# A change to a kernel

A Trainium2 kernel in raw Bass. Each change is traced through the code before it is run; then its result is given, and at the end why.

## The inputs

From the reference program:

~~~python
D_MODEL = 1024
BATCH = 1
SEQ = 256
DEPTH = 1
PLE_DIM = 256
EPS = 1e-6
GDN_HEADS = 8
GDN_DK = 128
GDN_DV = 128
GDN_CONV = 4
GDN_CHUNK = 64
GDN_QK = GDN_HEADS * GDN_DK
GDN_V = GDN_HEADS * GDN_DV
FOX_HEADS = 16
FOX_HD = 64
FOX_W = FOX_HEADS * FOX_HD
FOX_QBLOCK = 128
N_EXPERTS = 64
TOP_K = 8
D_EXPERT = 256
D_SHARED = 256
ROUTED_SCALE = 2.5
MOE_TOKEN_BLOCK = 128
IN_SPLITS = (2 * GDN_QK + GDN_V, GDN_V, GDN_HEADS, GDN_HEADS, 3 * FOX_W, FOX_HEADS, 2 * D_MODEL)
D_IN = 2 * GDN_QK + 2 * GDN_V + 2 * GDN_HEADS + 3 * FOX_W + FOX_HEADS + 2 * D_MODEL
kernel_name = 'hybrid_gdn_fox_moe_block'
_drawn_inputs = setup_inputs
def setup_inputs(seed: int = 0) -> dict:
    key = jax.random.key(seed)
    ks = jax.random.split(key, 32)
    f32 = jnp.float32
    L = DEPTH
    def nrm(k, shape, fan_in):
        return jax.random.normal(k, shape, f32) * (fan_in ** -0.5)
    def gain(k, shape):
        return 1.0 + 0.05 * jax.random.normal(k, shape, f32)
    dt = jnp.exp(jax.random.uniform(ks[5], (L, GDN_HEADS), f32, math.log(1e-3), math.log(0.1)))
    return {
        'x': jax.random.normal(ks[0], (BATCH, SEQ, D_MODEL), f32),
        'p': jax.random.normal(ks[1], (DEPTH, BATCH, SEQ, PLE_DIM), f32),
        'norm_mix': gain(ks[2], (L, D_MODEL)),
        'w_in': nrm(ks[3], (L, D_MODEL, D_IN), D_MODEL),
        'conv_w': nrm(ks[4], (L, GDN_CONV, 2 * GDN_QK + GDN_V), GDN_CONV),
        'a_log': jnp.log(jax.random.uniform(ks[6], (L, GDN_HEADS), f32, 1.0, 16.0)),
        'dt_bias': dt + jnp.log(-jnp.expm1(-dt)),
        'gdn_norm': gain(ks[7], (L, GDN_DV)),
        'fox_f_bias': 3.0 + 0.5 * jax.random.normal(ks[8], (L, FOX_HEADS), f32),
        'q_norm': gain(ks[9], (L, FOX_HD)),
        'k_norm': gain(ks[10], (L, FOX_HD)),
        'w_branch_gdn': nrm(ks[11], (L, GDN_V, D_MODEL), GDN_V),
        'w_branch_fox': nrm(ks[12], (L, FOX_W, D_MODEL), FOX_W),
        'w_out': nrm(ks[13], (L, D_MODEL, D_MODEL), D_MODEL),
        'norm_ffn': gain(ks[14], (L, D_MODEL)),
        'w_router': nrm(ks[15], (L, D_MODEL, N_EXPERTS), D_MODEL),
        'router_bias': 0.01 * jax.random.normal(ks[16], (L, N_EXPERTS), f32),
        'we_gate': nrm(ks[17], (L, N_EXPERTS, D_MODEL, D_EXPERT), D_MODEL),
        'we_up': nrm(ks[18], (L, N_EXPERTS, D_MODEL, D_EXPERT), D_MODEL),
        'we_down': nrm(ks[19], (L, N_EXPERTS, D_EXPERT, D_MODEL), D_EXPERT),
        'ws_gate': nrm(ks[20], (L, D_MODEL, D_SHARED), D_MODEL),
        'ws_up': nrm(ks[21], (L, D_MODEL, D_SHARED), D_MODEL),
        'ws_down': nrm(ks[22], (L, D_SHARED, D_MODEL), D_SHARED),
        'w_ple': nrm(ks[23], (L, PLE_DIM, D_MODEL), PLE_DIM),
        'ple_norm': gain(ks[24], (L, D_MODEL)),
        'ple_gate_norm': gain(ks[25], (L, D_MODEL)),
        'w_ple_gate': nrm(ks[26], (L, D_MODEL, D_MODEL), D_MODEL),
    }
def setup_inputs(seed=0):
    import zlib
    import numpy as np
    out = dict(_drawn_inputs(seed))
    spreads = {}
    factors = {'ple_norm': 3.012, 'ple_gate_norm': 7.603}
    for name, (base, spread) in spreads.items():
        noise = np.random.default_rng([zlib.crc32(name.encode()), seed]).standard_normal(out[name].shape)
        drawn = base * np.exp(spread * noise) if base else spread * noise
        out[name] = jnp.asarray(drawn.astype(out[name].dtype))
    for name, factor in factors.items():
        out[name] = (out[name] * factor).astype(out[name].dtype)
    return out
~~~

## The kernel

This version passes the check below. Parts that the changes do not touch are left out, as marked.

~~~python
from contextlib import ExitStack
import concourse.bass as bass
from concourse import mybir
P = 128
F32 = mybir.dt.float32
BF16 = mybir.dt.bfloat16
ALU = mybir.AluOpType
ACT = mybir.ActivationFunctionType
AX = mybir.AxisListType
S, D = 256, 1024
NT = S // P
KC = D // P
GH, DK = 8, 128
FH, FD = 16, 64
NE, TOPK, DE = 64, 8, 256
ROUTED_SCALE = 2.5
EPS = 1e-6
BLK = 32
# ... lines 19 to 21 left out
WT = 512
A_SLOTS = 3
CAP = 32
PAIRS = NE // 2
EW = KC * DE
PAIR_WORDS = 6 * EW
LOOKAHEAD = 4
SLOTS = 3
TURNS = tuple(len(range(i, PAIRS, SLOTS)) for i in range(SLOTS))
R_CONV, R_NPG, R_GDN, R_QN, R_KN, R_ALL = 0, 96, 104, 105, 106, 107
R_NMIX = 112
def bc(ap, axis, n):
    v = ap.unsqueeze(axis)
    shape = list(v.shape)
    shape[axis] = n
    return v.to_broadcast(shape)
# ... lines 38 to 51 left out
LAST_BANKS = (1, 2, 3, 4, 5, 6, 7, 0)
def bank_fills():
# ... lines 54 to 84 left out
            g += [(f"s.{2 * i + 4}", HEAD_BANKS), (f"s.{2 * i + 5}", HEAD_BANKS)]
        g += [(f"pv.{i}", HEAD_BANKS)]
    g += [(f"yf.{q}", PAIR_BANKS) for q in "ACBD"]
    g += [(f"pT2.{n}", HEAD_BANKS) for n in range(NT)]
# ... lines 89 to 96 stand in the diff
        i = turn.get(banks, 0)
        turn[banks] = i + 1
        b = banks[i % len(banks)]
        at[name] = (b, opened[b])
        opened[b] += 1
    return at, opened
def program(nc, x, p, norm_mix, w_in, conv_w, a_log, dt_bias, gdn_norm, fox_f_bias, q_norm, k_norm,
# ... lines 104 to 106 left out
    with ctx:
        def sb(name, shape, dt=F32):
            return ctx.enter_context(nc.sbuf_tensor(name, shape, dt))
        def sem(name):
            return ctx.enter_context(nc.semaphore(name))
        bank = [ctx.enter_context(nc.psum_tensor(f"bank{i}", [P, 512], F32)) for i in range(8)]
        h = sb("h", [P, NT, D])
        actT = sb("actT", [P, KC, S])
        ident = sb("ident", [P, P])
# ... lines 116 to 124 left out
        NX = NE + LOOKAHEAD
        posx = sb("posx", [P, NT, NX])
        gparts = sb("gparts", [P, NT, NX, 3], BF16)
        iota = sb("iota", [P, CAP])
        onehot = sb("onehot", [P, NT * 2 * CAP], BF16)
        own_gate = sb("own_gate", [P, 12])
        gpart = sb("gpart", [P, 12])
        identb = sb("identb", [P, P], BF16)
# ... lines 133 to 135 left out
        passes = sb("passes", [P, 3], mybir.dt.int32)
        gslot = sb("gslot", [P, 1])
# ... lines 138 to 141 left out
        def stats(n):
            lo = stat_used[0]
# ... lines 144 to 148 left out
        def at(lo, n):
            assert lo + n <= A_WORDS
            return arena[:, lo:lo + n]
# ... lines 152 to 156 left out
        def prob(lo, n=16):
# ... lines 158 to 193 left out
        d_in = [r[:, 4 * EW:6 * EW].rearrange("p (e w) -> p e w", e=2) for r in ering]
        D0, D1, D2 = (lo + 4 * EW for lo in pair_at)
        B0 = 3 * PAIR_WORDS
        hparts = at(B0, 3072).bitcast(BF16).rearrange("p (k n c) -> p k n c", k=3, n=NT)
        ngain = at(B0 + 2048, D)
        e_t = at(B0 + 3072, 2048).rearrange("p (n c) -> p n c", n=NT)
        xg = at(B0 + 5120, D).rearrange("p (c s) -> p c s", c=KC)
        y = at(B0 + 6144, D)
        wple = at(B0 + 5120, 2048).rearrange("p (c d) -> p c d", c=2)
        p_t = at(B0 + 7168, 512).rearrange("p (n c) -> p n c", n=NT)
        pT = at(B0 + 7680, 512).rearrange("p (c t) -> p c t", c=2)
# ... lines 205 to 220 stand in the diff
        GC = KC // 2
        GBLOCKS = ((0, 0, 0, WT), (0, 1, WT, D), (1, 1, WT, D), (1, 0, 0, S), (1, 0, S, WT))
        gb00, gb01 = wpg[0][:, :, 0:WT], wpg[0][:, :, WT:D]
        gb10, gb11 = wpg[1][:, :, 0:WT], wpg[1][:, :, WT:D]
# ... lines 225 to 247 left out
        drained = [sem(f"drained{i}") for i in range(8)]
# ... lines 249 to 268 left out
        mixed = sem("mixed")
        h_ready = sem("h_ready")
        sig_ready = sem("sig_ready")
        gates_ready = sem("gates_ready")
# ... lines 273 to 283 stand in the diff
        onehot_ready = sem("onehot_ready")
        xa_filled, xb_filled = sem("xa_filled"), sem("xb_filled")
        xa_ready, xb_ready = sem("xa_ready"), sem("xb_ready")
        place_filled, place_ready = sem("place_filled"), sem("place_ready")
        pgu_filled, psilu, phid_ready = sem("pgu_filled"), sem("psilu"), sem("phid_ready")
        phidT_filled, phidT_ready = sem("phidT_filled"), sem("phidT_ready")
        y_filled = [sem("y0_filled"), sem("y1_filled")]
        y_ready = [sem("y0_ready"), sem("y1_ready")]
        y_high, y_rest, y_mid, y_split = (sem(q) for q in ("y_high", "y_rest", "y_mid", "y_split"))
        last_spread = sem("last_spread")
        spread_made, place_half, iota_moved, gate_mask = (sem(q) for q in ("spread_made", "place_half", "iota_moved", "gate_mask"))
        added = sem("added")
        wpg_loaded = [sem(f"wpg{i}_loaded") for i in range(2)]
        rows_opened, h_placed = sem("rows_opened"), sem("h_placed")
# ... lines 298 to 305 left out
        place, opened = placed(bank_fills())
        def ps(name):
            return bank[place[name][0]]
        def wait_filled(eng, name):
            b, turn = place[name]
            eng.wait_ge(filled[b], turn + 1)
        def wait_drained(eng, name):
            b, turn = place[name]
            eng.wait_ge(drained[b], turn + 1)
# ... lines 315 to 330 left out
        def result(p, n, j):
            dst, lo = ((zs, 0), (merge, 0), (merge, D), (mix, 0), (mixf, 0))[p]
# ... lines 333 to 359 left out
        routerT = at(B0 + 7680, S)
# ... lines 361 to 365 left out
        sg = smallw[:, 0:NT * NE].rearrange("p (n e) -> p n e", n=NT)
        sel = smallw[:, NT * NE:2 * NT * NE].rearrange("p (n e) -> p n e", n=NT)
        gates = gbT[:, 0:NT * NE].rearrange("p (n e) -> p n e", n=NT)
        chosen = gbT[:, NT * NE:2 * NT * NE].rearrange("p (n e) -> p n e", n=NT)
        top = sb("top", [P, NT, 8])
        gsum = sb("gsum", [P, NT, 2])
        e_ss, e_ri = stats(2 * NT), stats(NT)
        @block.sync
        def _(sp):
# ... lines 375 to 439 left out
            def load_gate(s, pick):
                sp.dma_start(gu_in[s][:, 0], we_gate[0, pick].rearrange("e (q c) f -> q e (c f)", c=KC)).then_inc(gate_loaded[s], 16)
            def load_up(s, pick):
                sp.dma_start(gu_in[s][:, 1], we_up[0, pick].rearrange("e (q c) f -> q e (c f)", c=KC)).then_inc(up_loaded[s], 16)
# ... lines 444 to 446 left out
            def load_down(s, pick):
                sp.dma_start(d_in[s], we_down[0, pick].rearrange("e (q c) d -> q e (c d)", c=2)).then_inc(d_loaded[s], 16)
            def load_pair(s, pick, done):
                sp.wait_ge(pgate_filled, done)
                load_gate(s, pick)
                sp.wait_ge(pgu_filled, done)
                load_up(s, pick)
                sp.wait_ge(y_filled[1], done)
                load_down(s, pick)
# ... lines 456 to 460 left out
            sp.dma_start(ngain, norm_ffn.to_broadcast([P, D])).then_inc(ngain_loaded, 16)
# ... lines 462 to 464 left out
            sp.dma_start(sgw, ws_gate[0].rearrange("(q c) f -> q c f", c=KC)).then_inc(sgw_loaded, 16)
            load_gate_up(1, slice(2, 4))
            sp.wait_ge(half_filled, 3 * WO_ + 3)
            sp.wait_ge(t_made, 4 * WO_ + 4)
            load_up(2, slice(4, 6))
            wait_filled(sp, "wo.B")
            load_down(2, slice(4, 6))
# ... lines 472 to 487 stand in the diff
                load_pair(i % SLOTS, slice(2 * i, 2 * i + 2), i - SLOTS + 1)
            sp.wait_ge(passes_ready, 1)
            np_sp = sp.value_load(passes[0:1, 0:1], min_val=1, max_val=P // CAP)
            with sp.If(np_sp > 1):
                with sp.Fori(1, np_sp) as r:
# ... lines 493 to 497 left out
            sp.wait_ge(pgu_filled, sp.value_load(passes[0:1, 2:3], min_val=PAIRS - 2, max_val=PAIRS * (P // CAP) - 2))
            for j in range(2):
                sp.dma_start(wpg[j], w_ple_gate[0].rearrange("(c q) n -> q c n", q=P)[:, HC * j:HC * j + HC, :]).then_inc(wpg_loaded[j], 16)
            for i, (n, _, lo, hi) in enumerate(GBLOCKS):
                sp.wait_ge(out_ready, i + 1)
                sp.dma_start(out[0, n * P:(n + 1) * P, lo:hi], gt[:, n, lo:hi]).then_inc(out_stored, 16)
# ... lines 504 to 508 left out
            def seq(ins):
                steps[0] += 1
                ins.then_inc(pool_step, 1)
                pool.wait_ge(pool_step, steps[0])
# ... lines 513 to 577 left out
        def _(act):
            a = nc.scalar
            steps = [0]
            def seq(ins):
                steps[0] += 1
                ins.then_inc(act_step, 1)
                act.wait_ge(act_step, steps[0])
# ... lines 585 to 663 left out
            for j in range(2):
                lo = slice(0, 2 * BLK)
# ... lines 666 to 741 left out
            def normed_columns(n):
                for j in range(2):
                    drain(f"hT.{n}.{j}", actT[:, 4 * j:4 * j + 4, n * P:n * P + P])
            def first_part(n):
                act.wait_ge(xn_ready, NT + 2 * n + 2)
                a.activation(hparts[:, 0, n, :], hn[:, n, :], ACT.Copy).then_inc(first_parts, 1)
# ... lines 748 to 754 left out
            drain("routerT", routerT, cols_used=S)
            drain("router", sg[:, :, :], ACT.Sigmoid, cols_used=P)
            def place_rows(n):
                for j in range(2):
# ... lines 759 to 781 stand in the diff
                act.wait_ge(phidT_filled, t)
                a.activation(hidT, bank[7][:, 0:DE].rearrange("p (c t) -> p c t", c=2), ACT.Copy).then_inc(phidT_ready, 1)
# ... lines 784 to 800 stand in the diff
                    act.wait_ge(hsum_right, n + 1)
                    a.activation(hn[:, n, :], hsum[:, n, :], ACT.Square, accum_out=ss_x[2][:, n:n + 1]).then_inc(sumsq, 1)
                for i, (dst, b) in enumerate(((g1, 4), (g5, 6))):
                    act.wait_ge(pg_filled, (1, 3)[i])
                    a.activation(dst, bank[b][:, :], ACT.Copy).then_inc(gkept, 1)
                act.wait_ge(rinv_made, 3 * NT)
                for i, (n, _, lo, hi) in enumerate(GBLOCKS):
                    act.wait_ge(gjoined, (1, 3, 5, 6, 7)[i])
                    a.activation(gt[:, n, lo:hi], gt[:, n, lo:hi], ACT.Sigmoid, scale=rinv_x[2][:, n:n + 1]).then_inc(sg_ready, 1)
# ... lines 810 to 817 left out
        def _(pe):
            t = nc.tensor
            def open_bank(name):
                b, turn = place[name]
                if turn > 0:
                    pe.wait_ge(drained[b], turn)
                return bank[b]
            def close(ins, name):
                ins.then_inc(filled[place[name][0]], 1)
# ... lines 827 to 931 left out
            for c2 in range(12):
# ... lines 933 to 959 left out
                if c2 == 2:
# ... lines 961 to 963 left out
                    for k, m in enumerate((tri, ones)):
                        for n in range(NT):
                            lo = 48 * k + 24 * n
# ... lines 967 to 1164 left out
                    wait_drained(pe, f"hT.{n}.{j}")
            pe.wait_ge(router_loaded, 32)
            o = open_bank("routerT")
            for c in range(HC):
# ... lines 1169 to 1221 stand in the diff
                    for c in range(4):
                        for n in range(NT):
                            for k in range(3):
                                ins = t.matmul(bank[5 + half][:, c * P + n * 2 * CAP:c * P + (n + 1) * 2 * CAP], hparts[:, k, n, (4 * half + c) * P:(4 * half + c + 1) * P],
                                               onehot[:, n * 2 * CAP:(n + 1) * 2 * CAP], start=(k == 0), stop=(k == 2))
                    ins.then_inc(s, 1)
            def places(e2):
                t.transpose(bank[7][:, DE:DE + CAP * 2].bitcast(BF16), onehot[:, :], identb[:, :])
                t.matmul(bank[7][:, 400:412], onehot[:, :], gparts[:, :, e2, :], start=True, stop=True).then_inc(place_filled, 1)
            def add_parts(s):
# ... lines 1232 to 1237 left out
                ins.then_inc(added, 1)
            def add_whole():
                for j in range(2):
                    for n in range(NT):
                        hp = slice(2 * CAP * n, 2 * CAP * n + 2 * CAP)
                        ins = t.matmul(bank[2 * n + j][:, :], spread_last[hp, :], y[hp, WT * j:WT * j + WT],
# ... lines 1244 to 1261 stand in the diff
                    for c in range(KC):
                        for i in range(2 * NT):
# ... lines 1264 to 1290 stand in the diff
                        pe.wait_ge(xa_ready, before + 2)
                    for c in range(2):
                        for i in range(2 * NT):
                            ins = t.matmul(bank[4 + j][i * CAP:i * CAP + CAP, :], hidT[:, c, i * CAP:i * CAP + CAP],
                                           d_in[s][:, i % 2, c * D + WT * j:c * D + WT * j + WT], start=(c == 0), stop=(c == 1))
                    ins.then_inc(y_filled[j], 1)
            def triples(r, lo, hi):
                with pe.Fori(lo, hi) as k:
                    for i in range(1, SLOTS + 1):
# ... lines 1300 to 1313 stand in the diff
            shared_down(1)
            triples(0, 4, PAIRS // SLOTS)
# ... lines 1316 to 1324 stand in the diff
                        t.matmul(bank[2 * n + j][:, :], spread_last[hp, :], y[hp, WT * j:WT * j + WT],
                                 start=False, stop=True, skip_group_check=True).then_inc(added, 1)
                for n in range(NT):
                    pe.wait_ge(hsum_left, n + 1)
                    pe.wait_ge(hsum_right, n + 1)
                    for j in range(2):
                        for c in range(4):
                            ins = t.transpose(bank[2 * n + j][:, c * P:c * P + P], hsum[:, n, (4 * j + c) * P:(4 * j + c + 1) * P], ident[:, :])
                        ins.then_inc(hidT_filled, 1)
# ... lines 1334 to 1356 left out
                pe.wait_ge(hT_ready, 2 * NT)
                for half in range(2):
                    gate_product(bank[half][:, 0:S], actT[:, GC:KC, P:S], gdif[:, :, half * S:half * S + S])
            with pe.If(np_pe < 2):
# ... lines 1361 to 1367 stand in the diff
                    places(slice(0, 2))
                    first_pair(r)
                    triples(r, 0, PAIRS // SLOTS)
                    last_pair(r)
                finish(np_pe)
        @block.vector
        def _(dve):
# ... lines 1375 to 1380 left out
            def seq(ins):
                dve.wait_ge(dve_step, step(ins))
            def close(ins, name):
                ins.then_inc(drained[place[name][0]], 1)
# ... lines 1385 to 1413 left out
            for c2 in range(12):
                nm = f"qkv.{c2}"
                wait_filled(dve, nm)
                for s in range(4):
                    for i in range(2):
# ... lines 1419 to 1421 left out
                        dst = qkvT[:, ct, s:S]
# ... lines 1423 to 1613 left out
            def key_decays(*js):
                for j in js:
# ... lines 1616 to 1622 left out
                    dst = cbm[:, 2 * j:2 * j + 2, :]
# ... lines 1624 to 1795 left out
            def normed(n):
                dve.wait_ge(rinv_made, NT + n + 1)
                for j in range(2):
                    cs_ = slice(HC * j, HC * j + HC)
                    v.scalar_tensor_tensor(out=hn[:, n, WT * j:WT * j + WT].rearrange("p (c q) -> p c q", c=HC),
                                           in0=h[:, n, :].rearrange("p (q c) -> p c q", c=KC)[:, cs_, :], scalar=rinv_x[1][:, n:n + 1],
                                           in1=ngain.rearrange("p (q c) -> p c q", c=KC)[:, cs_, :], op0=ALU.mult, op1=ALU.mult).then_inc(xn_ready, 1)
# ... lines 1803 to 1807 left out
            dve.wait_ge(ngain_loaded, 16)
# ... lines 1809 to 1815 left out
            embedding(1, 0)
            def rest_of_parts(n):
                dve.wait_ge(first_parts, n + 1)
                dve.wait_ge(xn_ready, 3 * NT)
# ... lines 1820 to 1834 stand in the diff
                seq(v.max(top[:, n, :], sel[:, n, :]))
                seq(v.match_replace(out=gates[:, n, :], in_to_replace=top[:, n, :], in_values=sel[:, n, :], imm_value=-1e30))
                ins = v.tensor_tensor(chosen[:, n, :], gates[:, n, :], sel[:, n, :], ALU.not_equal)
                if n == 1:
# ... lines 1839 to 1861 stand in the diff
            for k in range(2, P // CAP):
                seq(v.scalar_tensor_tensor(out=q, in0=m, scalar=float(CAP * k), in1=q, op0=ALU.is_gt, op1=ALU.add))
# ... lines 1864 to 1895 stand in the diff
                up = bank[4][:, DE:2 * DE].rearrange("p (q c) -> p c q", c=2)
                v.scalar_tensor_tensor(out=hid.rearrange("p (c q) -> p c q", c=2), in0=sil.rearrange("p (q c) -> p c q", c=2),
                                       scalar=gslot[:, 0:1], in1=up, op0=ALU.mult, op1=ALU.mult).then_inc(phid_ready, 1)
            def take(following, before):
                dve.wait_ge(xb_filled, before + 2)
                v.tensor_copy(xg[:, 4:8, :], bank[6][:, :].rearrange("p (c s) -> p c s", c=4)).then_inc(xb_ready, 1)
                dve.wait_ge(place_filled, before + 2)
                dve.wait_ge(phid_ready, before + 1)
                v.tensor_tensor(gpart[:, :], bank[7][:, 400:412], own_gate[:, :], ALU.mult).then_inc(place_half, 1)
                v.tensor_copy(spread[following], bank[7][:, DE:DE + CAP * 2].bitcast(BF16)).then_inc(spread_made, 1)
                dve.wait_ge(place_half, before + 1)
                v.tensor_reduce(gslot[:, :], gpart[:, :], AX.X, ALU.add).then_inc(place_ready, 1)
# ... lines 1908 to 1920 stand in the diff
                dve.wait_ge(y_rest, splits + 1)
# ... lines 1922 to 1929 stand in the diff
                             r * (PAIRS - 1) + k * SLOTS + i)
                last = r * PAIRS + (PAIRS - 1)
                hidden(last)
# ... lines 1933 to 1942 stand in the diff
                        dve.wait_ge(hidT_filled, NT + 2 * n + j + 1)
                        src = bank[2 * n + j][:, :].rearrange("p (a b) -> p a b", a=4)
                        v.tensor_tensor(actT[:, 4 * j:4 * j + 4, n * P:n * P + P], src, bc(cols[:, R_NPG + 4 * j:R_NPG + 4 * j + 4], 2, P), ALU.mult).then_inc(hT_ready, 1)
# ... lines 1946 to 1952 stand in the diff
                v.tensor_tensor(gtok[1], a00, a10, ALU.subtract).then_inc(gtok_made, 1)
                dve.wait_ge(gtok_made, 1)
                v.tensor_tensor(gtok[2], gtok[0], a00, ALU.subtract).then_inc(gtok_made, 1)
                dve.wait_ge(gdif_made, 1)
                dve.wait_ge(pg_filled, 1)
                dve.wait_ge(wpg_loaded[1], 16)
                v.tensor_tensor(gb00, gb11, gdif, ALU.subtract).then_inc(gdif_made, 1)
                dve.wait_ge(gtok_made, 3)
                v.tensor_tensor(gtok[3], a01, gtok[2], ALU.subtract).then_inc(gtok_made, 1)
                dve.wait_ge(erinv, NT)
                def gated_out(i):
                    n, _, lo, hi = GBLOCKS[i]
# ... lines 1965 to 1967 left out
                    v.tensor_tensor(o, o, hsum[:, n, lo:hi], ALU.add).then_inc(out_ready, 1)
# ... lines 1969 to 1971 left out
                v.tensor_tensor(gb01, gb11, gb01, ALU.subtract).then_inc(gdif_made, 1)
# ... lines 1973 to 2025 left out
~~~

## The check

Each version is built for the chip and then run in the instruction-level simulator with its race detector on. The run must end, and the outputs must be finite and agree with the reference within bounds. A version can fail by a data race, a semaphore race, a deadlock, NaN or inf, wrong values, a read of memory that it has not written, or a refusal by the build. The simulator fills memory that was never written with NaN and refuses most reads of bytes that still belong to an earlier tile.

## Change 1, to the kernel above

~~~diff
--- before.py
+++ after.py
@@ -89,8 +89,8 @@
     g += [(f"mT.{n}.{j}", HEAD_BANKS) for n, j in BLOCKS] + [("e.0.0", HEAD_BANKS)]
     g += [(f"wo.{q}", PAIR_BANKS) for q in "ACBD"]
     f = [f"hT.0.{j}" for j in range(2)] + ["e.0.1", "e.1.0"] + [f"hT.1.{j}" for j in range(2)]
-    f += ["e.1.1", "routerT", "router", "sh.0", "rank", "sh.1"]
-    return g + [(name, LAST_BANKS) for name in f]
+    g += [(name, LAST_BANKS) for name in f]
+    return g + [("e.1.1", (1,)), ("routerT", (0,)), ("router", (2,)), ("sg", (7,)), ("rank", (4,))]
 def placed(fills):
     opened, turn, at = [0] * 8, {}, {}
     for name, banks in fills:
@@ -205,16 +205,17 @@
         hid, sil = at(B0 + 7168, 256), at(B0 + 7424, 256)
         hidT = at(B0 + 7680, 256).rearrange("p (c t) -> p c t", c=2)
         spare = actT[:, :, :].rearrange("p c t -> p (c t)")
-        spread = [spare[:, P // 2 * i:P // 2 * (i + 1)].bitcast(BF16) for i in range(SLOTS)]
+        spreads = sb("spreads", [P, SLOTS * P], BF16)
+        spread = [spreads[:, P * i:P * i + P] for i in range(SLOTS)]
         spread_last = spare[:, 256:256 + P]
         yparts = spare[:, 512:2048].bitcast(BF16).rearrange("p (k d) -> p k d", k=3)
         hn = at(D0, 2048).rearrange("p (n c) -> p n c", n=NT)
         plen, ejunk = at(D0 + 2048, D), at(D0 + 3072, 512)
         sgw = at(D1, EW).rearrange("p (c f) -> p c f", c=KC)
-        suw = at(D0 + EW, EW).rearrange("p (c f) -> p c f", c=KC)
+        suw = h[:, :, :].rearrange("p n c -> p (n c)").rearrange("p (c f) -> p c f", c=KC)
         sdw = h[:, :, :].rearrange("p n c -> p (n c)").rearrange("p (c d) -> p c d", c=2)
         shid = [at(B0 + 5120, 256), wsm[:, :, :].rearrange("p c n -> p (c n)")]
-        ssil = [at(B0 + 7168 + 256 * i, 256) for i in range(2)]
+        ssil = [at(B0 + 6144 + 256 * i, 256) for i in range(2)]
         shidT = [wrt[:, 4 * i:4 * i + 4, :].rearrange("p a b -> p (a b)").rearrange("p (c t) -> p c t", c=2) for i in range(2)]
         wpg = [at(pair_at[2] + i * HC * D, HC * D).rearrange("p (c n) -> p c n", c=HC) for i in range(2)]
         gt = at(D2, 2048).rearrange("p (n c) -> p n c", n=NT)
@@ -273,11 +274,13 @@
         p_loaded, plen_loaded = sem("p_loaded"), sem("plen_loaded")
         sdw_loaded = sem("sdw_loaded")
         ess, erinv, hT_ready = sem("ess"), sem("erinv"), sem("hT_ready")
-        sgw_loaded, suw_loaded, sgw_read, ngain_loaded = (sem(q) for q in ("sgw_loaded", "suw_loaded", "sgw_read", "ngain_loaded"))
+        sgw_loaded, suw_loaded, ngain_loaded = (sem(q) for q in ("sgw_loaded", "suw_loaded", "ngain_loaded"))
         gate_loaded, up_loaded = ([sem(f"{q}_loaded{i}") for i in range(SLOTS)] for q in ("gate", "up"))
         pgate_filled = sem("pgate_filled")
         d_loaded = [sem(f"d_loaded{i}") for i in range(SLOTS)]
         gu_silu = sem("gu_silu")
+        sgate_filled, sup_filled, shid_made = (sem(q) for q in ("sgate_filled", "sup_filled", "shid_made"))
+        first_down_loaded = sem("first_down_loaded")
         hidT_filled, hidT_ready = sem("hidT_filled"), sem("hidT_ready")
         first_parts, parts_ready, gparts_ready = sem("first_parts"), sem("parts_ready"), sem("gparts_ready")
         passes_ready = sem("passes_ready")
@@ -472,16 +475,26 @@
             for n in range(NT):
                 for j in range(2):
                     wait_drained(sp, f"e.{n}.{j}")
+            def load_first_down(i, done):
+                sp.dma_start(d_in[0][:, i:i + 1], we_down[0, i:i + 1].rearrange("e (q c) d -> q e (c d)", c=2)).then_inc(done, 16)
+            load_first_down(1, first_down_loaded)
+            sp.wait_ge(h_placed, 2 * NT)
             sp.dma_start(suw, ws_up[0].rearrange("(q c) f -> q c f", c=KC)).then_inc(suw_loaded, 16)
-            sp.wait_ge(sgw_read, 1)
+            sp.wait_ge(parts_ready, NT)
+            load_first_down(0, d_loaded[0])
+            sp.wait_ge(sgate_filled, NT)
             load_down(1, slice(2, 4))
-            sp.wait_ge(h_placed, 2 * NT)
+            sp.wait_ge(pgate_filled, 1)
+            load_gate(0, slice(6, 8))
+            sp.wait_ge(pgu_filled, 1)
+            load_up(0, slice(6, 8))
+            sp.wait_ge(sup_filled, NT)
             sp.dma_start(sdw, ws_down[0].rearrange("(q c) d -> q c d", c=2)).then_inc(sdw_loaded, 16)
-            wait_filled(sp, "sh.0")
-            wait_filled(sp, "sh.1")
-            sp.wait_ge(parts_ready, NT)
-            load_down(0, slice(0, 2))
-            with sp.Fori(0, PAIRS // SLOTS - 1) as k:
+            sp.wait_ge(y_filled[1], 1)
+            load_down(0, slice(6, 8))
+            for s in range(1, SLOTS):
+                load_pair(s, slice(6 + 2 * s, 8 + 2 * s), s + 1)
+            with sp.Fori(1, PAIRS // SLOTS - 1) as k:
                 for s in range(SLOTS):
                     load_pair(s, bass.ds(k * 6 + (6 + 2 * s), 2), k * SLOTS + (s + 1))
             for i in range(PAIRS // SLOTS * SLOTS, PAIRS):
@@ -759,23 +772,19 @@
                     act.wait_ge(rows_opened, 2 * n + j + 1)
                     a.activation(bank[2 * n + j][:, :], h[:, n, WT * j:WT * j + WT], ACT.Copy).then_inc(h_placed, 1)
             place_rows(0)
+            place_rows(1)
             def shared_silu(n):
-                wait_filled(act, f"sh.{n}")
-                a.activation(ssil[n], ps(f"sh.{n}")[:, 0:DE], ACT.Silu).then_inc(gu_silu, 1)
+                act.wait_ge(sgate_filled, n + 1)
+                a.activation(ssil[n], ps("sg")[:, n * DE:n * DE + DE], ACT.Silu).then_inc(gu_silu, 1)
             def shared_columns(n):
                 act.wait_ge(hidT_filled, n + 1)
-                a.activation(shidT[n], bank[6 + n][:, 0:DE].rearrange("p (c t) -> p c t", c=2), ACT.Copy).then_inc(hidT_ready, 1)
+                a.activation(shidT[n], bank[4][:, n * DE:n * DE + DE].rearrange("p (c t) -> p c t", c=2), ACT.Copy).then_inc(hidT_ready, 1)
             def gathered(t):
                 act.wait_ge(xa_filled, t)
                 a.activation(xg[:, 0:4, :], bank[5][:, :].rearrange("p (c s) -> p c s", c=4), ACT.Copy).then_inc(xa_ready, 1)
             shared_silu(0)
-            place_rows(1)
-            shared_columns(0)
+            gathered(1)
             shared_silu(1)
-            gathered(1)
-            shared_columns(1)
-            act.wait_ge(passes_ready, 1)
-            np_act = act.value_load(passes[0:1, 0:1], min_val=1, max_val=P // CAP)
             def hidden(t):
                 act.wait_ge(pgu_filled, t)
                 a.activation(sil, bank[4][:, 0:DE], ACT.Silu).then_inc(psilu, 1)
@@ -784,17 +793,25 @@
             def output(t):
                 act.wait_ge(y_filled[0], t)
                 a.activation(y[:, 0:WT], bank[4][:, :], ACT.Copy).then_inc(y_ready[0], 1)
-            def experts(r):
-                with act.Fori(0, PAIRS - 1) as k:
+            def experts(r, opening=False):
+                if opening:
+                    hidden(1)
+                    shared_columns(0)
+                    shared_columns(1)
+                    gathered(2)
+                    output(1)
+                with act.Fori(1 if opening else 0, PAIRS - 1) as k:
                     hidden(r * PAIRS + k + 1)
                     gathered(r * PAIRS + k + 2)
                     output(r * PAIRS + k + 1)
                 hidden(r * PAIRS + PAIRS)
                 output(r * PAIRS + PAIRS)
-            experts(0)
+            experts(0, True)
+            act.wait_ge(passes_ready, 1)
+            np_act = act.value_load(passes[0:1, 0:1], min_val=1, max_val=P // CAP)
             def finish(r):
                 for n in range(NT):
-                    act.wait_ge(added, r * PAIRS + (2 * n + 2))
+                    act.wait_ge(added, r * PAIRS + (2 * n + 1))
                     a.activation(hsum[:, n, WT:D], bank[2 * n + 1][:, :], ACT.Copy).then_inc(hsum_right, 1)
                 for n in range(NT):
                     act.wait_ge(hsum_left, n + 1)
@@ -1169,53 +1186,48 @@
                 for q in range(2):
                     ins = t.matmul(o[NE * q:NE * q + NE, 0:S], wrt[:, HC * q + c, :], actT[:, HC * q + c, :], start=(c == 0), stop=(c == HC - 1))
             close(ins, "routerT")
-            pe.wait_ge(sgw_loaded, 16)
-            def shared(n, w, lo, chunks=range(KC)):
-                o = ps(f"sh.{n}")
+            def shared_gate(n, chunks):
                 for c in chunks:
-                    ins = t.matmul(o[:, lo:lo + DE], actT[:, c, n * P:n * P + P], w[:, c, :], start=(c == 0), stop=(c == KC - 1))
+                    ins = t.matmul(ps("sg")[:, n * DE:n * DE + DE], actT[:, c, n * P:n * P + P], sgw[:, c, :], start=(c == 0), stop=(c == KC - 1))
                 return ins
-            def open_rows(n, *held):
+            def open_rows():
                 pe.wait_ge(first_parts, 1)
-                for j in range(2):
-                    wait_drained(pe, held[j])
-                    t.matmul(bank[2 * n + j][:, :], identb[:, :], hparts[:, 0, 0, 0:WT], start=True, stop=True).then_inc(rows_opened, 1)
+                for b in range(2 * NT):
+                    pe.wait_ge(drained[b], opened[b])
+                    t.matmul(bank[b][:, :], identb[:, :], hparts[:, 0, 0, 0:WT], start=True, stop=True).then_inc(rows_opened, 1)
+            def shared_up(n):
+                for c in range(KC):
+                    ins = t.matmul(bank[6][:, n * DE:n * DE + DE], actT[:, c, n * P:n * P + P], suw[:, c, :], start=(c == 0), stop=(c == KC - 1))
+                ins.then_inc(sup_filled, 1)
             def shared_columns(n):
                 for c in range(2):
-                    ins = t.transpose(bank[6 + n][:, c * P:c * P + P], shid[n][:, c * P:c * P + P], ident[:, :])
+                    ins = t.transpose(bank[4][:, n * DE + c * P:n * DE + c * P + P], shid[n][:, c * P:c * P + P], ident[:, :])
                 ins.then_inc(hidT_filled, 1)
             def shared_down(n):
-                pe.wait_ge(hidT_ready, n + 1)
                 for j in range(2):
                     for c in range(2):
                         ins = t.matmul(bank[2 * n + j][:, :], shidT[n][:, c, :], sdw[:, c, WT * j:WT * j + WT],
                                        start=False, stop=False, skip_group_check=True)
-            o = open_bank("router")
-            open_bank("sh.0")
-            shared(0, sgw, 0, range(0, 2))
+            pe.wait_ge(sgw_loaded, 16)
+            open_bank("sg")
+            shared_gate(0, range(0, 2))
             wait_drained(pe, "routerT")
             pe.wait_ge(folds_made, 2)
+            o = open_bank("router")
             for n in range(NT):
                 ins = t.matmul(o[:, NE * n:NE * n + NE], routerT[:, n * P:n * P + P], fold64[:, :], start=True, stop=True)
             close(ins, "router")
-            shared(0, sgw, 0, range(2, KC))
-            open_rows(0, "routerT", "router")
-            open_bank("sh.1")
-            shared(1, sgw, 0, range(0, 4))
+            shared_gate(0, range(2, 5))
+            open_rows()
+            shared_gate(0, range(5, 7))
             pe.wait_ge(onehot_ready, 1)
             o = open_bank("rank")
             t.matmul(o[:, 0:2 * NE], stri[:, :], chosen[:, :, :], start=True, stop=True)
             close(t.matmul(o[:, 2 * NE:4 * NE], ones[:, :], chosen[:, :, :], start=True, stop=True), "rank")
-            shared(1, sgw, 0, range(4, KC)).then_inc(sgw_read, 1)
-            pe.wait_ge(suw_loaded, 16)
-            close(shared(0, suw, DE), "sh.0")
-            shared(1, suw, DE, range(0, 4))
-            for b in range(8):
-                if b not in (place["rank"][0], place["sh.1"][0]):
-                    pe.wait_ge(drained[b], opened[b])
-            open_rows(1, "sh.0", "rank")
-            shared_columns(0)
-            close(shared(1, suw, DE, range(4, KC)), "sh.1")
+            shared_gate(0, range(7, KC)).then_inc(sgate_filled, 1)
+            shared_gate(1, range(0, 6))
+            for b in (5, 6):
+                pe.wait_ge(drained[b], opened[b])
             def gather(t_):
                 pe.wait_ge(onehot_ready, t_ + 1)
                 for half, s in ((0, xa_filled), (1, xb_filled)):
@@ -1244,18 +1256,16 @@
                                        start=False, stop=False, skip_group_check=True)
                 ins.then_inc(added, 1)
             pe.wait_ge(parts_ready, NT)
-            wait_drained(pe, "rank")
-            pe.wait_ge(hidT_ready, 1)
             gather(1)
-            pe.wait_ge(gparts_ready, 1)
-            places(slice(0, 2))
-            pe.wait_ge(passes_ready, 1)
-            np_pe = pe.value_load(passes[0:1, 0:1], min_val=1, max_val=P // CAP)
-            def pair(s, prev, before, turn, e2, splits, columns=None):
+            shared_gate(1, range(6, KC)).then_inc(sgate_filled, 1)
+            def pair(s, prev, before, turn, e2, splits, opening=False):
                 pe.wait_ge(gate_loaded[s], turn * 16)
                 pe.wait_ge(xa_ready, before + 1)
                 pe.wait_ge(xb_ready, before + 1)
-                pe.wait_ge(y_ready[0], before + 1)
+                if opening:
+                    wait_drained(pe, "rank")
+                else:
+                    pe.wait_ge(y_ready[0], before)
                 for m, done in enumerate((pgate_filled, pgu_filled)):
                     if m == 1:
                         pe.wait_ge(up_loaded[s], turn * 16)
@@ -1264,27 +1274,39 @@
                             ins = t.matmul(bank[4][i * CAP:i * CAP + CAP, m * DE:m * DE + DE], xg[:, c, i * CAP:i * CAP + CAP],
                                            gu_in[s][:, m, i % 2, c * DE:c * DE + DE], start=(c == 0), stop=(c == KC - 1))
                     ins.then_inc(done, 1)
-                pe.wait_ge(y_ready[1], before + 1)
+                    if m == 0 and opening:
+                        pe.wait_ge(gu_silu, NT)
+                        pe.wait_ge(gparts_ready, 1)
+                        places(slice(0, 2))
+                if not opening:
+                    pe.wait_ge(y_ready[1], before)
                 pe.wait_ge(place_ready, before + 1)
-                if columns is not None:
-                    columns(1)
-                if prev is None:
-                    pe.wait_ge(last_spread, splits + 1)
+                if opening:
+                    pe.wait_ge(suw_loaded, 16)
+                    for n in range(NT):
+                        shared_up(n)
+                elif prev is None:
+                    pe.wait_ge(last_spread, splits)
                     add_whole()
                 else:
                     pe.wait_ge(y_split, splits)
                     add_parts(prev)
                 pe.wait_ge(phid_ready, before + 1)
-                if columns is not None:
-                    pe.wait_ge(hidT_ready, 2)
                 for c in range(2):
                     ins = t.transpose(bank[7][:, c * P:c * P + P], hid[:, c * P:c * P + P], ident[:, :])
                 ins.then_inc(phidT_filled, 1)
+                if opening:
+                    pe.wait_ge(shid_made, NT)
+                    for n in range(NT):
+                        shared_columns(n)
                 if e2 is not None:
                     gather(before + 2)
                 pe.wait_ge(phidT_ready, before + 1)
                 if e2 is not None:
                     places(e2)
+                if opening:
+                    pe.wait_ge(hidT_ready, NT)
+                    pe.wait_ge(first_down_loaded, 16)
                 pe.wait_ge(d_loaded[s], turn * 16)
                 for j in range(2):
                     if j == 1 and e2 is not None:
@@ -1300,14 +1322,15 @@
                         s = i % SLOTS
                         pair(s, i - 1, r * PAIRS + k * SLOTS + i, r * TURNS[s] + k + (2 if s == 0 else 1), bass.ds(k * 6 + (2 * i + 2), 2),
                              r * (PAIRS - 1) + k * SLOTS + i)
-            def first_pair(r, columns=None):
-                pair(0, None, r * PAIRS, r * TURNS[0] + 1, slice(2, 4), r, columns)
+            def first_pair(r, opening=False):
+                pair(0, None, r * PAIRS, r * TURNS[0] + 1, slice(2, 4), r, opening)
             def last_pair(r):
                 pair(1, 0, r * PAIRS + (PAIRS - 1), r * TURNS[1] + TURNS[1], None, r * (PAIRS - 1) + (PAIRS - 1))
-            wait_drained(pe, "sh.1")
+            first_pair(0, True)
             pe.wait_ge(h_placed, 2 * NT)
-            first_pair(0, shared_columns)
             triples(0, 0, 2)
+            pe.wait_ge(passes_ready, 1)
+            np_pe = pe.value_load(passes[0:1, 0:1], min_val=1, max_val=P // CAP)
             pe.wait_ge(sdw_loaded, 16)
             shared_down(0)
             triples(0, 2, 4)
@@ -1316,9 +1339,9 @@
             last_pair(0)
             def finish(r):
                 last = r * PAIRS
-                pe.wait_ge(y_ready[0], last + 1)
-                pe.wait_ge(y_ready[1], last + 1)
-                pe.wait_ge(last_spread, r + 1)
+                pe.wait_ge(y_ready[0], last)
+                pe.wait_ge(y_ready[1], last)
+                pe.wait_ge(last_spread, r)
                 for n in range(NT):
                     hp = slice(2 * CAP * n, 2 * CAP * n + 2 * CAP)
                     for j in range(2):
@@ -1361,7 +1384,7 @@
                 finish(1)
             with pe.Else():
                 with pe.Fori(1, np_pe) as r:
-                    pe.wait_ge(y_ready[1], r * PAIRS + 1)
+                    pe.wait_ge(y_ready[1], r * PAIRS)
                     pe.wait_ge(phidT_ready, r * PAIRS)
                     pe.wait_ge(place_ready, r * PAIRS)
                     gather(r * PAIRS + 1)
@@ -1820,15 +1843,15 @@
                 for j in range(2):
                     wait_filled(dve, f"hT.{n}.{j}")
                 seq(v.tensor_tensor(hn[:, n, :], hn[:, n, :], hparts[:, 0, n, :], ALU.subtract))
+            def middle_part(n):
                 seq(v.tensor_copy(hparts[:, 1, n, :], hn[:, n, :]))
-                if n == 1:
-                    shared_hidden(0)
+            def last_part(n):
                 v.tensor_tensor(hparts[:, 2, n, :], hn[:, n, :], hparts[:, 1, n, :], ALU.subtract).then_inc(parts_ready, 1)
             rest_of_parts(0)
+            middle_part(0)
+            last_part(0)
             embedding(1, 1)
-            wait_drained(dve, "e.1.1")
-            for j in range(2):
-                v.memset(y[:, WT * j:WT * j + WT], 0.0).then_inc(y_ready[j], 1)
+            rest_of_parts(1)
             wait_drained(dve, "router")
             for n in range(NT):
                 seq(v.tensor_tensor(sel[:, n, :], sg[:, n, :], rbias[:, :], ALU.add))
@@ -1839,23 +1862,33 @@
                     ins.then_inc(onehot_ready, 1)
                 else:
                     seq(ins)
-            dve.wait_ge(onehot_ready, 1)
-            for n in range(NT):
-                seq(v.tensor_tensor(gates[:, n, :], chosen[:, n, :], sg[:, n, :], ALU.mult))
-                seq(v.tensor_reduce(gsum[:, n, 0:1], gates[:, n, :], AX.X, ALU.add))
-                seq(v.reciprocal(gsum[:, n, 1:2], gsum[:, n, 0:1]))
-                seq(v.tensor_scalar(gates[:, n, :], gates[:, n, :], gsum[:, n, 1:2], ROUTED_SCALE, ALU.mult, ALU.mult))
-            def shared_hidden(n):
-                dve.wait_ge(gu_silu, n + 1)
-                up = ps(f"sh.{n}")[:, DE:2 * DE].rearrange("p (q c) -> p c q", c=2)
-                close(v.tensor_tensor(shid[n].rearrange("p (c q) -> p c q", c=2), ssil[n].rearrange("p (q c) -> p c q", c=2), up, ALU.mult), f"sh.{n}")
+            middle_part(1)
             wait_filled(dve, "rank")
             px = posx[:, :, 0:NE]
             seq(v.tensor_scalar(px, ps("rank")[:, 0:2 * NE].rearrange("p (n c) -> p n c", n=NT), 1.0, None, ALU.add))
             seq(v.tensor_tensor(px, px, chosen[:, :, :], ALU.mult))
             seq(v.tensor_scalar(px, px, -1.0, None, ALU.add))
             seq(v.tensor_scalar(posx[:, :, NE:NX], posx[:, :, 0:LOOKAHEAD], -float(CAP), None, ALU.add))
+            def place_tokens(e2):
+                dst = onehot[:, :].rearrange("p (n e s) -> p n e s", n=NT, e=2)
+                return v.tensor_tensor(dst, bc(bc(iota[:, :], 1, 2), 1, NT), bc(posx[:, :, e2], 3, CAP), ALU.is_equal).then_inc(onehot_ready, 1)
+            place_tokens(slice(0, 2))
+            last_part(1)
+            for n in range(NT):
+                seq(v.tensor_tensor(gates[:, n, :], chosen[:, n, :], sg[:, n, :], ALU.mult))
+                seq(v.tensor_reduce(gsum[:, n, 0:1], gates[:, n, :], AX.X, ALU.add))
+                seq(v.reciprocal(gsum[:, n, 1:2], gsum[:, n, 0:1]))
+                seq(v.tensor_scalar(gates[:, n, :], gates[:, n, :], gsum[:, n, 1:2], ROUTED_SCALE, ALU.mult, ALU.mult))
             close(v.tensor_reduce(gsum[:, 0, 0:1], ps("rank")[:, 2 * NE:4 * NE], AX.X, ALU.max), "rank")
+            dve.wait_ge(xb_filled, 1)
+            v.tensor_copy(xg[:, 4:8, :], bank[6][:, :].rearrange("p (c s) -> p c s", c=4)).then_inc(xb_ready, 1)
+            r1 = sel[:, :, :]
+            gp = lambda k: gparts[:, :, 0:NE, k]
+            seq(v.tensor_copy(gp(0), gates[:, :, :]))
+            seq(v.tensor_tensor(r1, gates[:, :, :], gp(0), ALU.subtract))
+            seq(v.tensor_copy(gp(1), r1))
+            seq(v.tensor_tensor(gp(2), r1, gp(1), ALU.subtract))
+            v.tensor_copy(gparts[:, :, NE:NX, :], gparts[:, :, 0:LOOKAHEAD, :]).then_inc(gparts_ready, 1)
             wait_drained(dve, "rank")
             m, q = gsum[:, 0, 0:1], gsum[:, 0, 1:2]
             seq(v.tensor_scalar(q, m, float(CAP), 1.0, ALU.is_gt, ALU.add))
@@ -1864,32 +1897,17 @@
             seq(v.tensor_copy(passes[:, 0:1], q))
             seq(v.tensor_scalar(passes[:, 1:2], q, float(PAIRS // 2), None, ALU.mult))
             v.tensor_scalar(passes[:, 2:3], q, float(PAIRS), -2.0, ALU.mult, ALU.add).then_inc(passes_ready, 1)
-            r1 = sel[:, :, :]
-            gp = lambda k: gparts[:, :, 0:NE, k]
-            seq(v.tensor_copy(gp(0), gates[:, :, :]))
-            seq(v.tensor_tensor(r1, gates[:, :, :], gp(0), ALU.subtract))
-            seq(v.tensor_copy(gp(1), r1))
-            seq(v.tensor_tensor(gp(2), r1, gp(1), ALU.subtract))
-            v.tensor_copy(gparts[:, :, NE:NX, :], gparts[:, :, 0:LOOKAHEAD, :]).then_inc(gparts_ready, 1)
-            dve.wait_ge(passes_ready, 1)
-            def place_tokens(e2):
-                dst = onehot[:, :].rearrange("p (n e s) -> p n e s", n=NT, e=2)
-                return v.tensor_tensor(dst, bc(bc(iota[:, :], 1, 2), 1, NT), bc(posx[:, :, e2], 3, CAP), ALU.is_equal).then_inc(onehot_ready, 1)
-            place_tokens(slice(0, 2))
-            rest_of_parts(1)
-            shared_hidden(1)
-            v.memset(spread_last, 0.0).then_inc(last_spread, 1)
-            def gathered(t, s):
-                dve.wait_ge(xb_filled, t)
-                v.tensor_copy(xg[:, 4:8, :], bank[6][:, :].rearrange("p (c s) -> p c s", c=4)).then_inc(xb_ready, 1)
-                dve.wait_ge(place_filled, t)
-                seq(v.tensor_copy(spread[s], bank[7][:, DE:DE + CAP * 2].bitcast(BF16)))
-                seq(v.tensor_tensor(gpart[:, :], bank[7][:, 400:412], own_gate[:, :], ALU.mult))
-                v.tensor_reduce(gslot[:, :], gpart[:, :], AX.X, ALU.add).then_inc(place_ready, 1)
             dve.wait_ge(gate_mask, 1)
-            gathered(1, 0)
+            dve.wait_ge(place_filled, 1)
+            seq(v.tensor_copy(spread[0], bank[7][:, DE:DE + CAP * 2].bitcast(BF16)))
+            seq(v.tensor_tensor(gpart[:, :], bank[7][:, 400:412], own_gate[:, :], ALU.mult))
+            v.tensor_reduce(gslot[:, :], gpart[:, :], AX.X, ALU.add).then_inc(place_ready, 1)
             place_tokens(slice(2, 4))
-            np_dve = dve.value_load(passes[0:1, 0:1], min_val=1, max_val=P // CAP)
+            def shared_hidden(n):
+                dve.wait_ge(gu_silu, n + 1)
+                dve.wait_ge(sup_filled, n + 1)
+                up = bank[6][:, n * DE:n * DE + DE].rearrange("p (q c) -> p c q", c=2)
+                v.tensor_tensor(shid[n].rearrange("p (c q) -> p c q", c=2), ssil[n].rearrange("p (q c) -> p c q", c=2), up, ALU.mult).then_inc(shid_made, 1)
             def hidden(before):
                 dve.wait_ge(psilu, before + 1)
                 dve.wait_ge(place_ready, before + 1)
@@ -1908,13 +1926,16 @@
             def output(before):
                 dve.wait_ge(y_filled[1], before + 1)
                 v.tensor_copy(y[:, WT:D], bank[5][:, :]).then_inc(y_ready[1], 1)
-            def pair(following, before, e2, splits):
+            def pair(following, before, e2, splits, opening=False):
                 hidden(before)
+                if opening:
+                    for n in range(NT):
+                        shared_hidden(n)
                 take(following, before)
                 place_tokens(e2)
                 output(before)
-                dve.wait_ge(y_ready[0], before + 2)
-                dve.wait_ge(y_ready[1], before + 2)
+                dve.wait_ge(y_ready[0], before + 1)
+                dve.wait_ge(y_ready[1], before + 1)
                 v.tensor_copy(yparts[:, 0, :], y).then_inc(y_high, 1)
                 dve.wait_ge(y_high, splits + 1)
                 v.tensor_tensor(y, y, yparts[:, 0, :], ALU.subtract).then_inc(y_rest, 1)
@@ -1922,8 +1943,8 @@
                 v.tensor_copy(yparts[:, 1, :], y).then_inc(y_mid, 1)
                 dve.wait_ge(y_mid, splits + 1)
                 v.tensor_tensor(yparts[:, 2, :], y, yparts[:, 1, :], ALU.subtract).then_inc(y_split, 1)
-            def experts(r):
-                pair(1, r * PAIRS, slice(4, 6), r * (PAIRS - 1))
+            def experts(r, opening=False):
+                pair(1, r * PAIRS, slice(4, 6), r * (PAIRS - 1), opening)
                 with dve.Fori(0, PAIRS // SLOTS) as k:
                     for i in range(1, SLOTS + 1):
                         pair((i + 1) % SLOTS, r * PAIRS + k * SLOTS + i, bass.ds(k * 6 + (2 * i + 4), 2),
@@ -1933,10 +1954,12 @@
                 dve.wait_ge(spread_made, last)
                 v.tensor_copy(spread_last, spread[1]).then_inc(last_spread, 1)
                 output(last)
-            experts(0)
+            experts(0, True)
+            dve.wait_ge(passes_ready, 1)
+            np_dve = dve.value_load(passes[0:1, 0:1], min_val=1, max_val=P // CAP)
             def finish(r):
                 for n in range(NT):
-                    dve.wait_ge(added, r * PAIRS + (2 * n + 1))
+                    dve.wait_ge(added, r * PAIRS + 2 * n)
                     v.tensor_copy(hsum[:, n, 0:WT], bank[2 * n][:, :]).then_inc(hsum_left, 1)
                 for n in range(NT):
                     for j in range(2):
@@ -1946,7 +1969,7 @@
                 dve.wait_ge(hT_ready, 2 * NT)
                 a00, a01 = actT[:, 0:GC, 0:P], actT[:, GC:KC, 0:P]
                 a10, a11 = actT[:, 0:GC, P:S], actT[:, GC:KC, P:S]
-                dve.wait_ge(added, r * PAIRS + 4)
+                dve.wait_ge(added, r * PAIRS + 3)
                 v.tensor_tensor(gtok[0], a10, a11, ALU.add).then_inc(gtok_made, 1)
                 dve.wait_ge(wpg_loaded[0], 16)
                 v.tensor_tensor(gdif, gb01, gb00, ALU.subtract).then_inc(gdif_made, 1)
~~~

### Trace

1. Hunks in order.
 - `bank_fills`: "e.1.1" goes to bank 1, "routerT" 0, "router" 2, new "sg" 7, "rank" 4. "sh.0" and "sh.1" are gone.
 - Buffers: `spread` moves from `actT` to new `spreads`. `suw` moves into `h`. `ssil` moves to B0+6144.
 - Semaphores: `sgw_read` goes; `sgate_filled`, `sup_filled`, `shid_made`, `first_down_loaded` are added.
 - SP: the first down load is split per expert, `suw` loads after `h_placed`, and slot 0's second turn is unrolled.
 - ACT: both `place_rows` run early, silus read "sg", columns read bank 4, and `experts(0, True)` is peeled. `added` counts drop by one.
 - PE: `shared_gate` (bank 7), `shared_up` (bank 6), `shared_columns` (bank 4), one `open_rows`, an opening pair without `add_whole`. `y_ready` and `last_spread` counts drop by one.
 - DVE: both memsets go, parts are split into three functions, gates and gparts move, `shared_hidden` sits in the opening pair, and counts drop.

2. Bank placement. The six entries left under `LAST_BANKS` take banks 1 to 6: hT.0.0=1, hT.0.1=2, e.0.1=3, e.1.0=4, hT.1.0=5, hT.1.1=6. Then e.1.1=1, routerT=0, router=2, sg=7, rank=4. "sg" is never closed or drained. Does anything wait for that drain? The full-bank waits are `for b in range(2 * NT)` and `for b in (5, 6)`, so bank 7 is not among them. Bank 4's rank is drained through `wait_drained(pe, "rank")` in the opening pair.

3. SP loads. `load_first_down(1, ...)` writes D0+2048..4096, where `plen` and `ejunk` lay, after every e drain; the removed `suw` load used the same range behind those same waits. Part 0 writes D0..D0+2048 (`hn`) after `parts_ready` 2, whose increments come from the last subtractions that read `hn`. `d_loaded[0]` reaches 16 for turn 1 and 32 after `load_down(0, slice(6, 8))`; expert 1's half has its own semaphore, and PE waits on both. Slots 1 and 2 load 8:10 and 10:12 with done 2 and 3. The loop at k=1 starts at 12 with done 4, and its last trip k=8 ends at slice 58:60 with done 27. No pick is skipped.

4. `suw` in `h`. SP waits `h_placed` 4, so ACT's four reads of `h` are over. DVE's `normed` reads precede `xn_ready`, the hT drains, and the drains that `open_rows` waits on. `sdw` overwrites the same 2048 words after `sup_filled` 2. That is ordered.

5. Overlays at B0. `ssil` at B0+6144..6656 lies on `wple` and `y`. Could a silu overwrite `wple` too early? `sgate_filled` follows the embedding matmuls in PE order. `output(1)` writes `y` only after `y_filled[0]`, which follows PE's `shid_made` wait, so the `ssil` reads are over. `shid[0]` lies on xg[0:4]: DVE writes it after `psilu`, hence after `pgu_filled`; ACT's `gathered(2)` overwrites it after `xa_filled` 2, which PE gives after the transposes of `shid`. Both directions close.

6. Counts. Without the memsets, pair t leaves `y_ready` at t, and DVE waits `before + 1`: 1 on the first pair, matching. PE waits `before`. `added`: pass 0 gives 31, then finish gives four more. ACT needs 32+2n+1, namely 33 and 35. DVE needs 32 and 34, and `added` 35 at the end. All match. In pass r=1, `last_spread` splits=1 is met by pass 0's copy.

7. DVE order. `dve.wait_ge(onehot_ready, 1)` was removed before reads of `chosen`. `wait_filled(dve, "rank")` replaces it, since PE issued the rank matmuls only after `onehot_ready` 1. `place_tokens(slice(2, 4))` overwrites `onehot` after `place_filled` 1, past gather(1) and places. `r1=sel` follows `seq` instructions. `yparts` overwrites `actT` after `y_ready` 1, past `shared_up`.

8. Deadlock in the opening. PE gate products need xa_ready 1 (ACT after silu 0) and xb_ready 1. `gu_silu` 2 needs `sgate_filled` 2, already issued. `place_ready` comes from DVE after `place_filled`. `phid_ready` needs psilu. ACT copies hidT, then waits `hidT_filled` 1, which PE gives after `shid_made` 2. DVE gives `shid_made` after `sup_filled`. There is no cycle.

9. Bank 7, accumulation first. Group 0's chunks 0..1, 2..4, 5..6 and 7 have no other start in bank 7 between them; group 1's start at c=0 comes afterwards, so no partial sum is lost.

10. Bank 7, access by two engines. PE issues `shared_gate(0, range(7, KC)).then_inc(sgate_filled, 1)` and directly `shared_gate(1, range(0, 6))`, which writes bank 7 columns 256..511. ACT at `sgate_filled` 1 runs `a.activation(ssil[n], ps("sg")[:, n * DE:n * DE + DE], ACT.Silu)`, reading bank 7 columns 0..255 on all partitions. Does anything hold PE? Between the closing chunk and the six matmuls there is no wait; the first `gu_silu` wait is inside the opening pair. The PSUM page of the Trainium skill states that a TensorE write and a ScalarE read of one bank and quadrant at the same time collide even at disjoint columns, and must be guarded by bank. ACT is free once the four `place_rows` are done, and those rows were opened before chunks 5..7, so the overlap is plausible. In any case, nothing orders it.

11. The same shape in bank 6. `shared_up(0)` raises `sup_filled` to 1 and PE goes on with `shared_up(1)` in columns 256..511. DVE's `shared_hidden(0)` waits `gu_silu` 1 and `sup_filled` 1 only, then reads columns 0..255. No wait lies between. DVE must first get through `hidden(0)`, so timing may hide it, but the order is missing.

12. The same shape in bank 4. `shared_columns(0)` gives `hidT_filled` 1, and ACT copies bank 4 columns 0..255 while PE transposes n=1 into columns 256..511 with no wait. The old code used `bank[6 + n]`, separate banks, and read sh.n only after both its halves were closed. The retained pair likewise waits `phidT_ready` before `places`.

13. Weighing. Loads, overlays, counts and waits close. The fault met first is bank 7: PE writes the second token half of "sg" while ACT may read the first, followed by the like pairs in banks 6 and 4. The forecast is a PSUM bank conflict reported as a race. The remaining doubt is whether disjoint columns of one bank are reported by the detector.

Verdict before the run: it fails with a data race (chance of passing: 27 in 100).

### Result

The version failed with a data race.

~~~text
PsumBankConflict: PSUM bank conflict (core 0): Activation READ(bank7) and the earlier PE WRITE(bank7) both use PSUM bank 7, partitions 0-31, and nothing orders them: the earlier instruction is PE instruction #1086 and engine Activation is only synchronized with PE instructions through #1080.
Prior Instruction I-2576 :  PE Matmult out=[dt.float32@bank7_set+256:[[512, 128], [1, 256]]] in=[dt.float32@arena_set+21760:[[45056, 128], [1, 256]], dt.float32@actT_set+1408:[[2048, 128], [1, 128]]] start_tensor_calc=False stop_tensor_calc=False tile_size=(128, 128) tile_position=(0, 0) 
Current Instruction I-911 : ACT Activation wait:S[sgate_filled]>=1 out=[dt.float32@arena_set+43008:[[45056, 128], [1, 256]]] in=[dt.float32@bank7_set:[[512, 128], [1, 256]], 0, 1, 0] func=ActivationFunctionType.Silu  update:S[gu_silu]++1
~~~

## Trying a fix

Step 10 found this: PE #1086 is the n=1 `shared_gate` write at `bank7_set+256`, and ACT I-911, released by `sgate_filled` >= 1, reads `bank7_set`. Each reader must wait until both halves are written. Steps 11 and 12 name the same slip in banks 6 and 4; all three waits become `NT`.

~~~diff
--- before.py
+++ after.py
@@ -775,8 +775,8 @@
             place_rows(1)
             def shared_silu(n):
-                act.wait_ge(sgate_filled, n + 1)
+                act.wait_ge(sgate_filled, NT)
                 a.activation(ssil[n], ps("sg")[:, n * DE:n * DE + DE], ACT.Silu).then_inc(gu_silu, 1)
             def shared_columns(n):
-                act.wait_ge(hidT_filled, n + 1)
+                act.wait_ge(hidT_filled, NT)
                 a.activation(shidT[n], bank[4][:, n * DE:n * DE + DE].rearrange("p (c t) -> p c t", c=2), ACT.Copy).then_inc(hidT_ready, 1)
             def gathered(t):
@@ -1906,5 +1906,5 @@
             def shared_hidden(n):
                 dve.wait_ge(gu_silu, n + 1)
-                dve.wait_ge(sup_filled, n + 1)
+                dve.wait_ge(sup_filled, NT)
                 up = bank[6][:, n * DE:n * DE + DE].rearrange("p (q c) -> p c q", c=2)
                 v.tensor_tensor(shid[n].rearrange("p (c q) -> p c q", c=2), ssil[n].rearrange("p (q c) -> p c q", c=2), up, ALU.mult).then_inc(shid_made, 1)
~~~

Each reader now follows PE's last shared write in its bank; `gu_silu`, `shid_made` and `hidT_ready` already hold PE's next writes. The new risk is a cycle, but PE reaches `sgate_filled` 2 before it waits for `xa_ready`, and gives both `sup_filled` and both `hidT_filled` increments without needing the delayed reads. No count changes. What remains is a second fault hidden behind the first, in the many moved waits or in left-out lines. Chance of passing: 82 in 100.

The patched version passed the check.

The pass confirms that waiting for `NT` cures the reported conflict without a deadlock; the patched version was not run on a chip. The bank 6 and 4 hunks were not tested alone. Given up: reading one half while PE writes the other, and `gathered(1)` now stands behind both gate halves. A PE wait before each second half would also do. The forecast errs on `sup_filled` and `hidT_filled`: `pe.wait_ge(gu_silu, NT)` stands before `shared_up` and needs ACT's delayed silus, and `pe.wait_ge(shid_made, NT)` stands before `shared_columns` and needs DVE's delayed reads. No cycle results, since PE raises `sgate_filled` to 2 before the first of these waits and `sup_filled` to 2 before the second.

## Why change 1 failed

The rule that decides the case, from the PSUM page of the Trainium skill, goes by bank and quadrant: a TensorE write and another engine's read must be ordered even where their columns are disjoint.

In the passing kernel the two halves were `sh.0` and `sh.1`, separate fills, and the silu waited on `wait_filled(act, f"sh.{n}")`, raised after both gate and up products.

On a chip the run can go wrong when the accesses coincide: the PSUM page gives error 1004 and wrong data for the reader.

The trace in hindsight. The forecast before the first run was right, and step 10 decided it. Step 2 rests on the left-out lines of `bank_fills` (`placed` itself is printed), and step 5 on left-out embedding matmuls. Step 13's doubt, whether disjoint columns of one bank are reported, is settled: they are. The like faults of steps 11 and 12 were not reached by the failing run; the patched version has neither, since it waits `sup_filled` and `hidT_filled` for `NT`. Whether each would have been reported alone is not run.

To carry over. When a change packs two products into column halves of one PSUM bank, check every TensorE write to that bank against each reader on another engine that shares a quadrant with it. Each such write must either be finished before the reader starts or wait for the reader; the signal of the reader's own half does not order a write of the other half that PE issues after it.
